# A change to a kernel

A Trainium2 kernel in raw Bass. Each change is traced through the code before it is run; then its result is given, and at the end why.

## The inputs

From the reference program:

~~~python
D_MODEL = 1024
BATCH = 1
SEQ = 256
DEPTH = 1
N_META = 16
BLOCK = 128
PREFIX = BLOCK
N_PAD = PREFIX - N_META
ATT_HEADS = 16
ATT_KV_HEADS = 2
ATT_GROUP = ATT_HEADS // ATT_KV_HEADS
ATT_HEAD_DIM = 64
WINDOW = 128
RET_HEADS = 4
RET_KEY_DIM = 128
RET_VALUE_DIM = 256
ATT_Q_W = ATT_HEADS * ATT_HEAD_DIM
ATT_KV_W = ATT_KV_HEADS * ATT_HEAD_DIM
RET_QK_W = RET_HEADS * RET_KEY_DIM
RET_V_W = RET_HEADS * RET_VALUE_DIM
GATE_W = 2 * D_MODEL
SPLIT_POINTS = (ATT_Q_W,
                ATT_Q_W + ATT_KV_W,
                ATT_Q_W + 2 * ATT_KV_W,
                ATT_Q_W + 2 * ATT_KV_W + RET_QK_W,
                ATT_Q_W + 2 * ATT_KV_W + 2 * RET_QK_W,
                ATT_Q_W + 2 * ATT_KV_W + 2 * RET_QK_W + RET_V_W,
                ATT_Q_W + 2 * ATT_KV_W + 2 * RET_QK_W + 2 * RET_V_W)
IN_WIDTH = ATT_Q_W + 2 * ATT_KV_W + 2 * RET_QK_W + 2 * RET_V_W + GATE_W
N_EXPERTS = 32
TOP_K = 4
D_FF = 1024
SWIGLU_ALPHA = 1.702
SWIGLU_LIMIT = 7.0
EPS = 1e-5
def setup_inputs(seed: int = 0) -> dict:
    key = jax.random.key(seed)
    ks = jax.random.split(key, 20)
    f32 = jnp.float32
    nrm = lambda k, s, sc: jax.random.normal(k, s, f32) * sc
    return {
        "x": nrm(ks[0], (BATCH, SEQ, D_MODEL), 1.0),
        "meta_tokens": nrm(ks[1], (N_META, D_MODEL), 1.0),
        "mix_norm_gain": 1.0 + nrm(ks[2], (DEPTH, D_MODEL), 0.02),
        "w_in": nrm(ks[3], (DEPTH, D_MODEL, IN_WIDTH), D_MODEL ** -0.5),
        "q_norm_gain": 1.0 + nrm(ks[4], (DEPTH, ATT_HEAD_DIM), 0.02),
        "k_norm_gain": 1.0 + nrm(ks[5], (DEPTH, ATT_HEAD_DIM), 0.02),
        "attn_sinks": nrm(ks[6], (DEPTH, ATT_HEADS), 0.5),
        "w_attn_branch": nrm(ks[7], (DEPTH, ATT_Q_W, D_MODEL), ATT_Q_W ** -0.5),
        "w_ret_branch": nrm(ks[8], (DEPTH, RET_V_W, D_MODEL), RET_V_W ** -0.5),
        "w_out": nrm(ks[9], (DEPTH, D_MODEL, D_MODEL), D_MODEL ** -0.5),
        "ffn_norm_gain": 1.0 + nrm(ks[10], (DEPTH, D_MODEL), 0.02),
        "w_router": nrm(ks[11], (DEPTH, D_MODEL, N_EXPERTS), D_MODEL ** -0.5),
        "b_router": nrm(ks[12], (DEPTH, N_EXPERTS), 0.01),
        "w_gate_up": nrm(ks[13], (DEPTH, N_EXPERTS, D_MODEL, 2 * D_FF), D_MODEL ** -0.5),
        "b_gate_up": nrm(ks[14], (DEPTH, N_EXPERTS, 2 * D_FF), 0.01),
        "w_down": nrm(ks[15], (DEPTH, N_EXPERTS, D_FF, D_MODEL), D_FF ** -0.5),
        "b_down": nrm(ks[16], (DEPTH, N_EXPERTS, D_MODEL), 0.01),
    }
def setup_inputs(seed=0):
    import zlib
    import numpy as np
    out = dict(_drawn_inputs(seed))
    spreads = {}
    factors = {'q_norm_gain': 6.981,
     'k_norm_gain': 4.021,
     'b_router': 3.115,
     'b_gate_up': 8.0,
     'b_down': 8.0}
    for name, (base, spread) in spreads.items():
        noise = np.random.default_rng([zlib.crc32(name.encode()), seed]).standard_normal(out[name].shape)
        drawn = base * np.exp(spread * noise) if base else spread * noise
        out[name] = __import__('jax').numpy.asarray(drawn.astype(out[name].dtype))
    for name, factor in factors.items():
        out[name] = (out[name] * factor).astype(out[name].dtype)
    return out
~~~

## The kernel

This version passes the check below. Parts that the changes do not touch are left out, as marked.

~~~python
from contextlib import ExitStack
import numpy as np
import concourse.bass as bass
from concourse import mybir
F32 = mybir.dt.float32
I32 = mybir.dt.int32
U32 = mybir.dt.uint32
ALU = mybir.AluOpType
ACT = mybir.ActivationFunctionType
AX = mybir.AxisListType
P = 128
D = 1024
KC = D // P
META, TOK = 16, 256
ALL = META + TOK
BLK = 128
HEADS, DH = 16, 64
PAIRS = HEADS // 2
RH, RDK, RDV = 4, 128, 256
EXPERTS, TOPK, FF = 32, 4, 1024
# ... lines 21 to 25 left out
UCOL = 256
CAP = 64
# ... lines 28 to 37 left out
P1, P6, P7, P5, P3, P4, P2 = range(7)
# ... lines 39 to 72 left out
STEPS, UNIT_OF, FREE_AFTER = step_table()
AT = {c: i for i, c in enumerate(STEPS)}
# ... lines 75 to 80 left out
    at = 0
# ... lines 82 to 90 left out
    at = 0
# ... lines 92 to 100 left out
        at, n = CONST_COLS[name]
# ... lines 102 to 130 left out
def build(nc, xT, mix_w, consts, params, b_down, w_gate_up, w_down, out):
    with ExitStack() as ctx:
# ... lines 133 to 143 left out
        def cut(reg, at, shape, parts=P):
# ... lines 145 to 151 left out
        x_sb = cut(region(KC * ALL), 0, (KC, ALL))
# ... lines 153 to 167 left out
        gate_sb, e_out = cut(r_gate, 0, (2, 2 * TOK)), cut(r_gate, 0, (D,))
# ... lines 169 to 191 left out
        meta_pair = cut(r_p, 2 * TOK, (2 * META,))
# ... lines 193 to 197 left out
        sel, selw, selwT = cut(r_p, 0, (2, 2 * CAP)), cut(r_p, 256, (2, 2 * CAP)), cut(r_p, 512, (TOK,))
# ... lines 199 to 215 left out
        q_norm, q_rho, q_slope = (cut(small, 32 * i, (2, PAIRS, 2)) for i in range(3))
        v_tok = region(2)
        gain_rows = region(KC)
# ... lines 219 to 242 left out
        def quarter(h, n=QUARTER):
            return slice(QUARTER * h, QUARTER * h + n)
# ... lines 245 to 249 left out
        gain_split, gain_by_half = (cut(r_rq, 16 * EXPERTS + KC * i, (2, KC // 2)) for i in range(2))
        slopes = const("slopes").rearrange("p (b j x) -> p b j x", b=2, x=2)
        ps = ctx.enter_context(nc.psum_tensor("ps", [P, 8, 512], F32))
        PROJ, SCORE, PT_META, PT, PV = 0, 2, 4, 5, 7
        COUNT, WT, LOGIT = 2, 6, 3
        GATE, UP, DOWN, ADD, Y = 0, 2, 4, 6, 4
        folded, folded_sq = ps[:, COUNT, TOK:TOK + 2 * EXPERTS], ps[:, PROJ, 0:2]
        totals = ps[:, UP + 1, TOK:TOK + EXPERTS]
        add_ps = ps[:, ADD:ADD + 2, :].rearrange("p b (c t) -> p b c t", t=TOK)
# ... lines 259 to 266 left out
        early_in, params_in, late_in, bdown_in = sem("early_in"), sem("params_in"), sem("late_in"), sem("bdown_in")
# ... lines 268 to 274 left out
        proj_done, proj_read = sem("proj_done"), sem("proj_read")
        k_sq, k_stat, k_root = sem("k_sq"), sem("k_stat"), sem("k_root")
        k_ready, v_turned, v_ready = sem("k_ready"), sem("v_turned"), sem("v_ready")
        q_sq, q_stat, q_root, q_ready = sem("q_sq"), sem("q_stat"), sem("q_root"), sem("q_ready")
# ... lines 279 to 293 left out
        rows_ready = sem("rows_ready")
# ... lines 295 to 303 left out
        bias_split, bias_in, added = sem("bias_split"), sem("bias_in"), sem("added")
# ... lines 305 to 310 left out
        summed, stored = sem("summed"), sem("stored")
# ... lines 312 to 320 left out
            return landed[u % NP], 16 * (u // NP + 1)
        def unit_weights(u):
            return unit_place(u).rearrange("p (k n) -> p k n", k=KC)
        u_norm = ring[:, 10].rearrange("p (k t) -> p k t", k=KC)
        w_sums = ring[:, 6:9].rearrange("p i (j k n) -> p i j k n", j=2, k=HALF)
        u_sums = ring[:, 9].rearrange("p (s k t) -> p s k t", s=4, k=HALF)
        y_sums = ring[:, 11].rearrange("p (s k t) -> p s k t", s=4, k=HALF)
        in_tmp, in_p, in_att, in_norm = r_tmp[:, 1024:], r_p[:, 7 * TOK:], r_att, ring[:, 10]
        def partial(n):
            return cut((in_tmp, in_tmp, in_tmp, in_p, in_p, in_p, in_att, in_att, in_att, in_norm)[n], 0, (4, TOK))
        def gated(n):
            return cut({7: in_att, 9: in_norm}[n], 1024, (2, 2 * TOK))
        def value_chunk(i):
            return ring[:, 11, VALUE_AT + i * ALL:VALUE_AT + (i + 1) * ALL] if i < 7 else tmp[:, 0, VALUE_AT:VALUE_AT + ALL]
        def value_columns(i, first, n):
            of, at = (ring[:, 11], VALUE_AT + i * ALL) if i < 7 else (tmp[:, 0], VALUE_AT)
            return of[:, at + first:at + first + n]
        def tile_operand(kind):
            of = u_norm if kind in ("rg", "ga", "gr") else attT
            return yT if kind == "wr" else of.rearrange("p k (b t) -> p k b t", b=2)
        def tile_sums(kind):
            return y_sums if kind in ("wa", "wr") else u_sums
        def tile_weights(n):
            u = UNIT_OF[TILES[n] + (0,)]
# ... lines 345 to 385 left out
        def _(sp):
            for h in range(2):
                sp.dma_start(x_sb[:, 4 * h:4 * h + 4], xT[:, 4 * h:4 * h + 4]).then_inc(x_in[h], 16)
# ... lines 389 to 417 left out
            def behind_values():
                sp.wait_ge(proj_done, AT[("rv", KC - 1)] + 1)
# ... lines 420 to 426 left out
            def behind_attention():
                sp.wait_ge(proj_read, AT[("wa", 1, P2)] + 1)
                first_unit(1)
            def behind_sums():
                sp.wait_ge(proj_done, AT[("gr", 1, P4)] + 1)
                first_unit(2)
            def first_units():
                sp.wait_ge(proj_done, AT[("wr", 1, P4)] + 1)
                first_unit(3)
                sp.wait_ge(proj_done, AT[("wr", 1, P2)] + 1)
# ... lines 437 to 471 left out
            def last_down_units(m, odd, lap, first_q, pieces):
                for n in range(4):
# ... lines 474 to 477 left out
                    if n == 3 and pieces == 2:
                        for jj in range(2):
                            part = slice(jj * D, (jj + 1) * D)
                            sp.dma_start(dst[:, :, part], src[:, :, part]).then_inc(tail_landed[jj], 16)
# ... lines 482 to 484 left out
            for u in range(1, NU):
                if u in early_units:
                    early_units[u]()
                if u == NP:
                    sp.wait_ge(bias_split, 1)
                    to = param("b_gate_up").rearrange("p (j n) -> p j n", j=4)
                    for a in range(4):
                        for j in range(4):
                            sp.dma_start(to[QUARTER * a:QUARTER * (a + 1), j], b_gu_by_row[j:P:4, a]).then_inc(bias_in, 16)
                    for a in range(2):
                        for j in range(2):
                            sp.dma_start(gain_by_half[64 * a:64 * (a + 1), j], gain_split[j:P:2, a]).then_inc(bias_in, 16)
# ... lines 497 to 503 left out
            over = sp.value_load(over_i[0:1, :], min_val=0, max_val=48)
            last_m = sp.compute_val(over + 14)
            with sp.Fori(2, last_m, 2) as m:
                lap_0 = sp.compute_val(m & 15)
                lap_1 = sp.compute_val((m + 1) & 15)
                lap_2 = sp.compute_val((m + 2) & 15)
                pair_units(m, 0, lap_1, lap_0)
                pair_units(m + 1, 1, lap_2, lap_1)
# ... lines 512 to 521 stand in the diff
            def project(c, halfway=None, features=range(KC), final=True):
                kind, i = STEPS[c]
                u = UNIT_OF[kind, i]
                if features[0] == 0:
                    if c == 0:
                        pe.wait_ge(first_landed, 16)
                    elif CHUNKS[2 * u] == (kind, i):
                        pe.wait_ge(*unit_landed(u))
                    if READ_AHEAD[c]:
                        pe.wait_ge(proj_read, READ_AHEAD[c])
                half = CHUNKS[2 * u:2 * u + 2].index((kind, i))
                w = unit_weights(u)
                for k in features:
# ... lines 535 to 540 left out
                    else:
                        rhs = u_sb[:, k, META:ALL]
                    columns = ALL if kind in ("k", "v", "rk", "rv") else TOK
                    last = mm(ps[:, PROJ + BANK[c], 0:columns], w[:, k, half * P:(half + 1) * P], rhs,
                              start=(k == 0), stop=(final and k == features[-1]), skip_group_check=True)
                return last
            def multiply(kind, t, g):
                c, n, u = AT[kind, t, g], TILES.index((kind, t)), UNIT_OF[kind, t, g]
# ... lines 549 to 551 left out
                if g == P1:
                    pe.wait_ge(*unit_landed(u))
                    if kind in ("rg", "ga", "gr"):
                        pe.wait_ge(u_normal, 1)
                    elif kind == "wa":
                        pe.wait_ge(att_read, PAIRS)
# ... lines 558 to 560 left out
                elif g == P6:
                    pe.wait_ge(x_summed, {"rg": 1, "ga": 1, "gr": 1, "wa": 2, "wr": 3}[kind])
# ... lines 563 to 576 left out
                pe.wait_ge(proj_read, READ_AHEAD[c])
                for k in range(HALF):
                    last = mm(ps[:, PROJ + BANK[c], 0:UCOL], left[:, k], right[:, k], start=(k == 0), stop=(k == HALF - 1),
# ... lines 580 to 590 left out
            def mix_stats():
                for k in range(KC):
                    if k == 4:
                        for _ in range(2):
                            mm(ps[:, PROJ + 1, 0:TOK], one_in[:, 0:P], one_in, start=True, stop=True)
# ... lines 596 to 598 left out
                    last = mm(ps[QUARTER * a:QUARTER * (a + 1), SCORE, 0:ALL], one_in[:, 0:QUARTER], xsq[:, k], start=(k < 4),
                              stop=(k >= 4), skip_group_check=True)
                last.then_inc(part_stat, 1)
            def mix_stats_folded():
                pe.wait_ge(part_copied, 1)
                mm(ps[:, SCORE, 0:ALL], one_in[:, 0:P], r_mix, start=True, stop=True).then_inc(mix_stat, 1)
                pe.wait_ge(landed[0], 16)
            def mix_roots_by_token():
                pe.wait_ge(mix_root, 1)
                pe.wait_ge(early_in, 16)
                for b in range(2):
                    last = mm(ps[:, PV, 32 + b:33 + b], root[0:1, META + b * BLK:META + (b + 1) * BLK],
                              ones[0:1, 0:1], start=True, stop=True)
                last.then_inc(mix_stat, 1)
            def q_stats(g):
# ... lines 614 to 617 left out
                for a in range(4):
                    last = mm(ps[quarter(a), PV, g * TOK:(g + 1) * TOK], con[:, at:at + QUARTER], q_squares[:, a],
# ... lines 620 to 629 left out
            def scores(j):
                if j == 0:
                    pe.wait_ge(proj_read, AT[("rq", 0)])
# ... lines 633 to 635 left out
                heads = (slice(0, DH), slice(DH, P))
                for x, f in enumerate(heads):
                    near = slice(BLK, ALL) if x == 0 else slice(0, B1K)
                    mm(ps[:, SCORE + x, 0:B1K], qT[f, j, 0:BLK], k_two[f, near], start=True, stop=True)
                for x, f in enumerate(heads):
                    last = mm(ps[:, SCORE + x, B1K:SCW], qT[f, j, BLK:TOK], k_two[f, :], start=True, stop=True)
                last.then_inc(scored, 1)
            def turn_probs(j):
# ... lines 644 to 648 left out
                keys = ((0, 2 * B1K + BLK, 2 * B1K), (B1K + META, 2 * B1K + B2K + META, 2 * B1K + B2K + B1K))
                for x in range(2):
                    for c, at in enumerate(keys[x]):
                        last = turn(ps[:, PT + x, c * BLK:(c + 1) * BLK], prob[:, j % 2, at:at + BLK], ident)
                last.then_inc(turned, 1)
            def attend(j):
                if j == 0:
                    pe.wait_ge(v_ready, 1)
                    pe.wait_ge(q_root, 2)
# ... lines 658 to 660 left out
                mm(ps[:, PV, 0:TOK], v_meta, probT_meta, start=True, stop=False, skip_group_check=True)
                heads = (slice(0, DH), slice(DH, P))
                for x, f in enumerate(heads):
                    mm(ps[f, PV, 0:TOK], v_kv[:, 0, f], probT[:, 3 * x:3 * x + 2], start=False, stop=False,
                       skip_group_check=True)
                for x, f in enumerate(heads):
                    last = mm(ps[f, PV, BLK:TOK], v_kv[:, 1, f], probT[:, 3 * x + 2], start=False, stop=True,
                              skip_group_check=True)
                last.then_inc(att_done, 1)
            def turn_value(i):
                bank = PT_META + i % 2
                if i == 0:
                    pe.wait_ge(zeros_set, 2)
                    pe.wait_ge(proj_read, AT[("rv", 2 * RH - 1)] + 1)
# ... lines 675 to 678 left out
                turn(ps[:, bank, 2 * P:3 * P], value_columns(i, META + BLK, BLK), ident).then_inc(rv_turned, 1)
            def ret_scores(h):
                if h == 0:
                    pe.wait_ge(score_read, PAIRS)
# ... lines 683 to 729 left out
            mm(ps[:, PT + 1, 0:ALL], const("heads2"), sq[:, 0, 0:ALL], start=True, stop=True).then_inc(k_stat, 1)
            pe.wait_ge(proj_read, AT[("v", 0)] + 1)
            turn(ps[0:QUARTER, PT_META, 0:P], meta_pair, ident)
            turn(ps[:, PT, 0:P], tmp[:, 1, META:META + BLK], ident)
            turn(ps[:, PT, P:2 * P], tmp[:, 1, META + BLK:ALL], ident).then_inc(v_turned, 1)
# ... lines 735 to 812 left out
            multiply("wr", 1, P6)
# ... lines 814 to 824 left out
            def route(g, n):
                pe.wait_ge(router_gained, 1)
                pe.wait_ge(proj_read, AT[("out", 4 * g + n - 1)] + 1)
                for i in range(n):
                    mm(ps[EXPERTS * i:EXPERTS * (i + 1), LOGIT, 0:TOK], w_rt[:, 4 * g + i], x_sb[:, 4 * g + i, META:ALL],
                       start=(g == 0), stop=(g == 1 or i == 3), skip_group_check=True)
                pe.wait_ge(h_sq, 4 * g + n)
                for i in range(n):
                    last = mm(ps[EXPERTS * i:EXPERTS * (i + 1), COUNT, 0:TOK], ones[:, 0:EXPERTS], hsq[:, i],
# ... lines 834 to 838 left out
            project(AT[("out", 0)], None, early, False)
            pe.wait_ge(merged_ready, 8)
            turn_merged(SCORE, (4, 5), (0,))
            project(AT[("out", 1)], None, early, False)
            pe.wait_ge(merged_copied, 5)
            for k in range(2):
                project(AT[("out", k)], None, late).then_inc(proj_done, 1)
            for k in range(2, KC):
                whole(AT[("out", k)], route_seventh if k == 7 else None)
                if k == 5:
                    route(0, 4).then_inc(routed, 1)
            def h_of(k, t):
                return x_sb[:, k, META + t * P:META + (t + 1) * P]
# ... lines 852 to 857 left out
            for t in range(2):
                mm(folded_sq[:, t:t + 1], part_sq[:, t * P:(t + 1) * P], fold[:, 0:1], start=(t == 0), stop=False,
                   skip_group_check=True)
            pe.wait_ge(logit_read, 1)
            for t in range(2):
                mm(folded[:, t * EXPERTS:(t + 1) * EXPERTS], part_logit[:, t * P:(t + 1) * P], fold, start=(t == 0),
                   stop=False, skip_group_check=True)
            pe.wait_ge(h_sq, KC)
            for t in range(2):
                last = mm(folded_sq[:, t:t + 1], hsq[:, 3, t * P:(t + 1) * P], ones[:, 0:1], start=False, stop=True,
                          skip_group_check=True)
            last.then_inc(h_folded, 1)
            pe.wait_ge(proj_read, NS)
            for t in range(2):
                last = mm(folded[:, t * EXPERTS:(t + 1) * EXPERTS], h_of(KC - 1, t), w_rt[:, KC - 1],
# ... lines 873 to 877 left out
            mm(ps[:, COUNT, 0:2 * EXPERTS], const("tri"), chosen.rearrange("p t e -> p (t e)"), start=True, stop=False,
               skip_group_check=True)
            mm(ps[:, COUNT, EXPERTS:2 * EXPERTS], ones, chosen[:, 0], start=False, stop=True,
               skip_group_check=True).then_inc(counted, 1)
            for t in range(2):
                last = mm(totals, ones, chosen[:, t], start=(t == 0), stop=(t == 1))
            last.then_inc(totalled, 1)
            def gather_rows(bank, k, at=None):
                bank, at = (bank + k // 4, k % 4) if at is None else (bank, at)
                for t in range(2):
                    last = mm(ps[:, bank, at * P:(at + 1) * P], u2tok[:, t, k * P:(k + 1) * P], sel[:, t],
# ... lines 889 to 896 left out
            halves = (slice(0, CAP), slice(CAP, 2 * CAP))
# ... lines 898 to 901 left out
            def gate_up_both(j, home, columns, bank=GATE, second_half=None, last_of_pair=False):
# ... lines 903 to 906 left out
                for b in range(4):
# ... lines 908 to 914 left out
                    for x, half in enumerate(halves):
                        at = x * 2048 + b * 512
                        rows = split_place(x, b * 512, b * 512 + 512) if home is None else w[:, at:at + 512]
                        last = mm(ps[half, bank + b], columns(j)[:, half], rows, start=(j == 0), stop=(j == 7))
# ... lines 919 to 921 left out
            def gate_up(i, where, columns, second_half):
                w = [landed_unit(where(2 * i + x)) for x in range(2)]
                for jj in range(2):
                    j = 2 * i + jj
                    for b in range(4):
# ... lines 927 to 929 left out
                        for x, half in enumerate(halves):
                            last = mm(ps[half, GATE + b], columns[:, j, half], w[x][:, at:at + 512],
# ... lines 932 to 934 left out
            def turn_hidden(n):
                pe.wait_ge(gates_copied, n + 1)
                pe.wait_ge(ups_copied, n + 1)
                for c in range(16):
                    last = turn(ps[:, GATE + c // 4, (c % 4) * P:(c % 4 + 1) * P], gu_raw[:, c], ident)
                last.then_inc(gu_turned, 1)
            def turn_weighted(m, before=None):
# ... lines 942 to 944 left out
                elif not isinstance(m, int):
                    pe.wait_ge(added, 4 * m - 5 if before is None else before)
                for t in range(2):
                    last = turn(ps[:, ADD, t * P:(t + 1) * P], selw[:, t], ident)
                last.then_inc(selw_turned, 1)
            def down_step(w, g, j, b, x):
                k = 4 * g + j
                return mm(ps[halves[x], DOWN + b], e_act[:, k, halves[x]], w[:, j * D + b * 512:j * D + (b + 1) * 512],
                          start=(k == 0), stop=(k == 7))
            def down(g, w):
                for b in range(2):
                    for j in range(4):
                        for x in range(2):
                            last = down_step(w[x], g, j, b, x)
                            if b == 1 and j == 3:
                                last.then_inc(dn_used, 1)
                    if g == 1 and b == 0:
                        last.then_inc(first_half, 1)
            def add_back_last(m, first):
                for b in range(4):
                    pe.wait_ge(eout_ready, 2 * m + 1 + b // 2)
                    for c in range(2):
# ... lines 967 to 974 stand in the diff
                        for x in range(2):
                            k = 4 * g + 2 * i + jj
                            at = 2048 * x + 1024 * jj + 512 * b
                            last = mm(ps[halves[x], DOWN + b], e_act[:, k, halves[x]], w[:, at:at + 512],
                                      start=(k == 0), stop=(k == 7))
                    if b == 0 and k == 7:
                        last.then_inc(first_half, 1)
                if 1 in rows:
                    last.then_inc(dn_used, 1)
            def add_back(m):
# ... lines 985 to 987 left out
                for b in range(4):
                    if not (first_sum and b < 2):
                        pe.wait_ge(added, 4 * m + b - 5)
                    for c in range(2):
                        at = (2 * b + c) * P
                        if first_sum:
                            mm(add_ps[:, b % 2, c], b_dn[:, at:at + P], wgtT, start=True, stop=False)
                            mm(add_ps[:, b % 2, c], e_out_0[:, at:at + P], selwT_0, start=False, stop=False)
                        last = mm(add_ps[:, b % 2, c], e_out[:, at:at + P], selwT, start=not first_sum, stop=True)
                    last.then_inc(summed, 1)
            def gather_some(bank, chunks, arrived):
                for at, c in enumerate(chunks):
# ... lines 1000 to 1038 left out
            def pair(m, odd=None, last_pair=False):
# ... lines 1040 to 1070 left out
                if not last_pair:
                    pe.wait_ge(sel_ready, m + 3)
                    pe.wait_ge(gate_read, m + 2)
                    gather(GATE)
# ... lines 1075 to 1085 left out
            last_m = pe.compute_val(over + 14)
            with pe.Fori(2, last_m, 2) as m:
                pair(m, 0)
                pair(m + 1, 1)
            pair(last_m, 0, True)
            pe.wait_ge(act_ready, last_m + 2)
            pe.wait_ge(eout_ready, 2 * last_m + 2)
            for n in range(3):
                down_both(landed_unit(place(last_m + 1, n, 1)), n // 2, n % 2)
                if n == 1:
                    turn_weighted(last_m + 1, 4 * last_m - 4)
            w = place(last_m + 1, 3, 1)[0]
# ... lines 1098 to 1100 left out
            pe.wait_ge(selwT_ready, last_m + 2)
            add_back_last(last_m + 1, False)
        @block.scalar
        def _(act):
            A = nc.scalar.activation
            act.dma_start(par[:, 0:KC], params[:, 0:KC]).then_inc(gain_in, 16)
            for h in range(2):
                act.wait_ge(x_in[h], 16)
                A(xsq[:, 4 * h:4 * h + 4], x_sb[:, 4 * h:4 * h + 4], ACT.Square).then_inc(squared, 1)
# ... lines 1110 to 1118 left out
            act.wait_ge(proj_read, 1)
            A(sq[:, 0, 0:ALL], tmp[:, 0, 0:ALL], ACT.Square).then_inc(k_sq, 1)
            def query(j):
                c = AT[("q", j)]
# ... lines 1123 to 1128 left out
                act.wait_ge(proj_read, c)
                A(qT[:, j], ps[:, PROJ + BANK[c], 0:TOK], ACT.Copy, scale=param("q_gain")).then_inc(proj_read, 1)
            act.dma_start(con[:, N_CONST_EARLY:N_CONST], consts[:, N_CONST_EARLY:N_CONST]).then_inc(late_in, 16)
# ... lines 1132 to 1150 left out
            for b in range(2):
                A(q_norm[:, b].rearrange("p (g a) x -> p g a x", g=2),
                  ps[:, PT_META].rearrange("p (g b a x) -> p b g a x", g=2, b=2, a=4)[:, b, :, :, 0:2], ACT.Sqrt,
                  bias=v_tok[:, b:b + 1]).then_inc(q_root, 1)
# ... lines 1155 to 1174 left out
            def first_product(kind, t):
                c = AT[kind, t, P1]
                act.wait_ge(proj_done, c + 1)
                act.wait_ge(proj_read, c)
                A(partial(TILES.index((kind, t)))[:, 0], ps[:, PROJ + BANK[c], 0:UCOL], ACT.Copy).then_inc(proj_read, 1)
            def gate(kind, t):
                act.wait_ge(proj_read, AT[kind, t, P2] + 1)
# ... lines 1182 to 1192 left out
            act.wait_ge(proj_read, AT[("rg", 1, P2)] + 1)
# ... lines 1194 to 1236 left out
            for k in range(KC):
# ... lines 1238 to 1242 left out
                act.wait_ge(proj_read, AT[("out", k)] + 1)
                A(hsq[:, k % 4], x_sb[:, k, META:ALL], ACT.Square).then_inc(h_sq, 1)
# ... lines 1245 to 1259 left out
            def raw_gate(n, bank=GATE):
# ... lines 1261 to 1269 left out
            def down_read(m):
                to = e_out_0 if isinstance(m, int) else e_out
# ... lines 1272 to 1275 left out
            def weights_read(m):
                to = selwT_0 if isinstance(m, int) else selwT
                act.wait_ge(selw_turned, m + 1)
                A(to, ps[:, ADD, 0:TOK], ACT.Copy).then_inc(selwT_ready, 1)
            act.wait_ge(pairs_ready, 1)
            over = act.value_load(over_i[0:1, :], min_val=0, max_val=48)
            last_m = act.compute_val(over + 14)
# ... lines 1283 to 1289 left out
            with act.Fori(1, last_m) as m:
# ... lines 1291 to 1294 left out
            raw_gate(last_m + 1)
            gate_sigmoid(last_m + 1)
            weights_read(last_m)
            down_read(last_m)
            weights_read(last_m + 1)
            down_read(last_m + 1)
        @block.vector
        def _(dve):
            V = nc.vector
            steps = [0]
            def link(ins):
                steps[0] += 1
                ins.then_inc(vec_step, 1)
                dve.wait_ge(vec_step, steps[0])
            dve.wait_ge(gain_in, 16)
            for h in range(2):
                dve.wait_ge(x_in[h], 16)
                for k in range(4 * h, 4 * h + 4):
                    last = V.tensor_scalar(u_sb[:, k], x_sb[:, k], param("mix_gain")[:, k:k + 1], None, ALU.mult)
                last.then_inc(gained, 1)
            dve.wait_ge(mix_root, 1)
            V.reciprocal(r_mix, root).then_inc(mix_r, 1)
            dve.wait_ge(mix_r, 1)
            def evict(c, dst):
                n = dst.shape[-1]
                dve.wait_ge(proj_done, c + 1)
                V.tensor_tensor(dst, ps[:, PROJ + BANK[c], 0:n], r_mix[:, ALL - n:ALL], ALU.mult).then_inc(proj_read, 1)
            evict(0, tmp[:, 0, 0:ALL])
            dve.wait_ge(proj_done, 2)
            dve.wait_ge(zeros_set, 1)
            for x, f in enumerate((slice(0, DH), slice(DH, P))):
                V.tensor_tensor(meta_pair[f, x * META:(x + 1) * META], ps[f, PROJ + 1, 0:META], r_mix[f, 0:META], ALU.mult)
            evict(1, tmp[:, 1, 0:ALL])
            dve.wait_ge(k_root, 1)
            dve.wait_ge(proj_read, 2)
            link(V.reciprocal(root, root))
            dve.wait_ge(params_in, 16)
            for to, part, f in ((0, slice(B1K, ALL), slice(0, DH)), (BLK, slice(META, B1K), slice(0, DH)),
                                (2 * BLK, slice(0, META), slice(0, DH)), (0, slice(0, ALL), slice(DH, P))):
                n = part.stop - part.start
                last = V.scalar_tensor_tensor(k_two[f, to:to + n], tmp[f, 0, part], param("k_gain")[f], root[f, part],
                                              ALU.mult, ALU.mult)
            last.then_inc(k_ready, 1)
            V.tensor_tensor(w_rt, w_rt, param("ffn_gain").rearrange("p (k o) -> p k o", o=1).to_broadcast([P, KC, EXPERTS]),
                            ALU.mult).then_inc(router_gained, 1)
            def sums_of(x, to):
                a11, a12, a21, a22 = x[:, 0:HALF, 0], x[:, HALF:KC, 0], x[:, 0:HALF, 1], x[:, HALF:KC, 1]
                link(V.tensor_tensor(to[:, 0], a21, a22, ALU.add))
                link(V.tensor_tensor(to[:, 1], to[:, 0], a11, ALU.subtract))
                V.tensor_tensor(to[:, 2], a11, a21, ALU.subtract)
                V.tensor_tensor(to[:, 3], a12, to[:, 1], ALU.subtract).then_inc(x_summed, 1)
            V.tensor_tensor(u_norm, u_sb[:, :, META:ALL],
                            r_mix[:, META:ALL].rearrange("p (o t) -> p o t", o=1).to_broadcast([P, KC, TOK]),
                            ALU.mult).then_inc(u_normal, 1)
            dve.wait_ge(u_normal, 1)
            sums_of(tile_operand("ga"), u_sums)
            def sum_weights(n, part):
                b11, b12, b21, b22 = tile_weights(n)
                t1, t2_t4, t3 = weight_sums(n)
                if part == 0:
                    u = UNIT_OF[TILES[n] + (P1,)]
                    dve.wait_ge(*unit_landed(u))
                    dve.wait_ge(*unit_landed(u + 1))
                    if n >= 3:
                        dve.wait_ge(proj_done, AT[TILES[n - 3] + (P2,)] + 1)
                    V.tensor_tensor(t1, b12, b11, ALU.subtract).then_inc(w_summed, 1)
                elif part == 1:
                    dve.wait_ge(w_summed, 3 * n + 1)
                    V.tensor_tensor(t2_t4, b22, t1, ALU.subtract).then_inc(w_summed, 1)
                else:
                    V.tensor_tensor(t3, b22, b12, ALU.subtract).then_inc(w_summed, 1)
            def last_sum(n):
                dve.wait_ge(proj_done, AT[TILES[n] + (P6,)] + 1)
                t2_t4 = weight_sums(n)[1]
                V.tensor_tensor(t2_t4, tile_weights(n)[2], t2_t4, ALU.subtract).then_inc(last_summed, 1)
            def place_of(c):
                kind, i = STEPS[c]
                return {"rq": rqT, "rk": rkT}[kind][:, i] if kind != "rv" else value_chunk(i)
            def bias_scores(i):
                dve.wait_ge(scored, i + 1)
                for x in range(2):
                    for b, (lo, hi) in enumerate(((0, B1K), (B1K, SCW))):
                        at = ALIBI_AT[b][x]
                        last = V.scalar_tensor_tensor(prob_of(i, b)[:, x], const("alibi")[:, at:at + hi - lo],
                                                      q_slope[:, b, i, x:x + 1], ps[:, SCORE + x, lo:hi],
                                                      ALU.mult, ALU.add)
                last.then_inc(score_read, 1)
                dve.wait_ge(score_read, i + 1)
                V.tensor_reduce(s_max[:, 0], prob_of(i, 0), AX.X, ALU.max)
                link(V.tensor_reduce(s_max[:, 1], prob_of(i, 1), AX.X, ALU.max))
                link(V.tensor_tensor(s_max, s_max, q_rho[:, :, i], ALU.mult))
                sink = sinks[:, i:i + 1].to_broadcast([P, 2, 2])
                link(V.tensor_tensor(s_max, s_max, sink, ALU.max))
                if i >= 1:
                    dve.wait_ge(exped, i)
                V.tensor_scalar(s_neg, s_max, -1.0, None, ALU.mult)
                V.tensor_tensor(s_sink, sink, s_max, ALU.subtract).then_inc(biased, 1)
            def normalise(i):
                dve.wait_ge(exped, i + 1)
                link(V.tensor_tensor(s_den, s_sum, s_esink, ALU.add))
                link(V.reciprocal(s_rec, s_den))
                for x in range(2):
                    for b in range(2):
# ... lines 1398 to 1422 stand in the diff
            def combine(kind, t, g):
                c, n = AT[kind, t, g], TILES.index((kind, t))
                one, two, three, four = (partial(n)[:, i] for i in range(4))
                part = (rg_tok if kind == "rg" else merged_tok)[:, :, t * 2 * UCOL:(t + 1) * 2 * UCOL]
                to = gate_sb if kind in ("ga", "gr") else gated(n) if kind == "wr" else part
                b = ps[:, PROJ + BANK[c], 0:UCOL]
                dve.wait_ge(proj_read, c)
                dve.wait_ge(proj_done, c + 1)
                if g == P1:
                    last = V.tensor_copy(one, b)
                elif g == P6:
                    last = V.tensor_tensor(two, one, b, ALU.add)
                elif g == P7:
                    last = V.tensor_tensor(three, two, b, ALU.add)
                elif g == P5:
                    V.tensor_tensor(quadrant(to, g), three, b, ALU.add)
                    last = V.tensor_tensor(four, two, b, ALU.add)
                else:
                    last = V.tensor_tensor(quadrant(to, g), {P3: four, P4: three, P2: one}[g], b, ALU.add)
                last.then_inc(proj_read, 1)
                if g in (P5, P3, P4, P2) and kind in ("wa", "wr"):
                    dve.wait_ge(gate_sig, t + 1 if kind == "wa" else t + 3)
                    dve.wait_ge(proj_read, c + 1)
                    q = quadrant(to, g)
                    link(V.tensor_tensor(q, q, quadrant(gate_sb, g), ALU.mult))
# ... lines 1448 to 1453 stand in the diff
                dve.wait_ge(rscored, h + 1)
                V.tensor_tensor(rs[:, h, 0:TOK], ps[:, SCORE, 0:TOK], decay[:, h], ALU.mult)
                V.tensor_tensor(rs[:, h, TOK:TOK + BLK], ps[:, SCORE, TOK:TOK + BLK], decay[:, h, 0:BLK],
                                ALU.mult).then_inc(rscore_read, 1)
                if h == 0:
                    dve.wait_ge(meta_scored, 1)
                    V.tensor_tensor(rs_meta, ps[:, SCORE + 1, 0:TOK], decay_meta, ALU.mult).then_inc(meta_read, 1)
            def gate_retention(h):
                dve.wait_ge(sig_done, h + 1)
                f = slice(h * RDV, (h + 1) * RDV)
                V.tensor_tensor(rg_tok[:, :, f], rg_tok[:, :, f], sig_rg[:, :, f], ALU.mult).then_inc(rg_gated, 1)
            def ret_out(h):
                bank = (SCORE, SCORE + 1, PT + 1, PV)[h]
                dve.wait_ge(rg_gated, h + 1)
                for b in range(2):
                    g = rg_tok[:, b, h * RDV:(h + 1) * RDV]
# ... lines 1470 to 1477 stand in the diff
            combine("rg", 0, P5)
            combine("rg", 0, P3)
            sum_weights(1, 1)
            combine("rg", 0, P4)
            sum_weights(1, 2)
            combine("rg", 0, P2)
            combine("rg", 1, P1)
            read_ret_scores(0)
            combine("rg", 1, P6)
            last_sum(1)
            combine("rg", 1, P7)
            read_ret_scores(1)
            sum_weights(2, 0)
            combine("rg", 1, P5)
            combine("rg", 1, P3)
            read_ret_scores(2)
            sum_weights(2, 1)
            combine("rg", 1, P4)
            read_ret_scores(3)
            sum_weights(2, 2)
            combine("rg", 1, P2)
            combine("ga", 0, P1)
            combine("ga", 0, P6)
            last_sum(2)
            combine("ga", 0, P7)
            dve.wait_ge(att_read, PAIRS)
            dve.wait_ge(rv_turned, 2 * RH - 1)
            sums_of(tile_operand("wa"), y_sums)
            combine("ga", 0, P5)
            sum_weights(3, 0)
            combine("ga", 0, P3)
            sum_weights(3, 1)
            combine("ga", 0, P4)
            sum_weights(3, 2)
            gate_retention(0)
            combine("ga", 0, P2)
            for h in range(1, RH):
                gate_retention(h)
            for n in range(3, 10):
# ... lines 1517 to 1520 left out
                combine(kind, t, P6)
                last_sum(n)
                combine(kind, t, P7)
                if n == 4:
                    dve.wait_ge(ret_root, 1)
                    link(V.reciprocal(ret_recs, ret_roots))
                    ret_out(0)
                if n < 9:
                    sum_weights(n + 1, 0)
                combine(kind, t, P5)
                if n == 4:
                    ret_out(1)
                combine(kind, t, P3)
                if n == 6:
                    dve.wait_ge(proj_done, AT[("wa", 1, P3)] + 1)
                    dve.wait_ge(y_copied, RH)
                    sums_of(yT, y_sums)
                if n < 9:
                    sum_weights(n + 1, 1)
                combine(kind, t, P4)
                if n < 9:
                    sum_weights(n + 1, 2)
                combine(kind, t, P2)
            def merge(c):
# ... lines 1545 to 1547 left out
                h = x_sb[:, i, META:ALL]
                V.tensor_tensor(h, h, b, ALU.add).then_inc(proj_read, 1)
            for c in range(AT[("out", 0)], NS):
                if c == AT[("out", KC - 1)]:
# ... lines 1552 to 1555 left out
            V.reciprocal(r_tok, root_tok).then_inc(h_r, 1)
            dve.wait_ge(h_r, 1)
            dve.wait_ge(logit_folded, 1)
            for t in range(2):
                last = V.scalar_tensor_tensor(logits[:, t], folded[:, t * EXPERTS:(t + 1) * EXPERTS], r_tok[:, t:t + 1],
                                              param("b_router"), ALU.mult, ALU.add)
            link(last)
            for t in range(2):
                last = V.max(top8[:, t], logits[:, t])
            link(last)
            dve.wait_ge(lowest_set, 1)
            link(V.tensor_copy(best[:, :, 0:TOPK], top8[:, :, 0:TOPK]))
            for t in range(2):
                last = V.match_replace(marked[:, t], best[:, t], padded[:, t], -LOWEST)
            link(last)
            V.tensor_tensor(chosen, marked[:, :, 0:EXPERTS], logits, ALU.not_equal).then_inc(chosen_ready, 1)
            V.tensor_scalar(neg_top, top8[:, :, 0], -1.0, None, ALU.mult).then_inc(top_ready, 1)
# ... lines 1573 to 1575 left out
            link(V.scalar_tensor_tensor(posm, pos, 1.0, chosen, ALU.add, ALU.mult))
# ... lines 1577 to 1583 left out
            def weigh(m, lap, rnd):
# ... lines 1585 to 1592 left out
                V.tensor_tensor(over, over, w.rearrange("p t (x o) -> p t x o", o=1).to_broadcast([P, 2, 2, CAP]),
                                ALU.mult).then_inc(selw_ready, 1)
            def gained_columns(to, of, first):
                n = to.shape[1]
                return V.tensor_tensor(to, of.rearrange("p (c s) -> p c s", s=2 * CAP),
                                       gain_rows[:, first:first + n].rearrange("p (c o) -> p c o", o=1).to_broadcast([P, n, 2 * CAP]),
                                       ALU.mult)
# ... lines 1600 to 1604 left out
            def hidden(n, lap, raw=GATE):
                def link(ins, k):
                    ins.then_inc(vec_step, 1)
                    dve.wait_ge(vec_step, 2 * n + step0 + k)
                def biased(out, bank, half, sem_read, sem_value):
                    for b in range(2):
                        bias = b_gu[:, 2 * half + b, bass.ds(2 * lap, 2)].rearrange("p x (k s) -> p k x s", s=1)
                        last = V.tensor_tensor(out[:, 4 * b:4 * b + 4].rearrange("p k (x s) -> p k x s", x=2),
                                               ps[:, bank + b].rearrange("p (k x s) -> p k x s", k=4, x=2),
                                               bias.to_broadcast([P, 4, 2, CAP]), ALU.add)
# ... lines 1615 to 1618 left out
                              ps[:, raw + 2:raw + 4].rearrange("p g (f j) -> p g j f", j=4)).then_inc(ups_copied, 1)
                dve.wait_ge(gu_turned, n + 1)
                biased(e_gate, GATE, 0, gate_read, n + 1)
                V.tensor_scalar(e_gate, e_gate, LIMIT, None, ALU.min).then_inc(gate_ready, 1)
                biased(e_up, UP, 1, up_biased, n + 1)
                link(V.tensor_scalar(e_up, e_up, LIMIT, -LIMIT, ALU.min, ALU.max), 1)
                link(V.scalar_tensor_tensor(e_up, e_up, 1.0, e_gate, ALU.add, ALU.mult), 2)
                dve.wait_ge(sig_ready, n + 1)
                if not (isinstance(n, int) and n == 0):
# ... lines 1628 to 1638 stand in the diff
                    select((m + 2) & 15, ((m + 2) >> 4) & 3)
                hidden(m + 1, (m + 1) & 15)
                if not last_pair:
                    columns_read(m + 2, xeT, GATE)
                    add_up(4 * m - 4)
            select(0, 0)
            for i, chunks in enumerate(((0, 1), (1, 2), (2, 4))):
                dve.wait_ge(half_gathered, i + 1)
# ... lines 1647 to 1652 left out
            link(V.tensor_tensor(wgt, wgt, chosen, ALU.mult))
            link(V.tensor_reduce(wsum, wgt, AX.X, ALU.add))
            link(V.reciprocal(wrec, wsum))
            V.tensor_scalar(wgt[:, 0], wgt[:, 0], wrec[:, 0:1], None, ALU.mult)
            V.tensor_scalar(wgt[:, 1], wgt[:, 1], wrec[:, 1:2], None, ALU.mult).then_inc(wgt_ready, 1)
            dve.wait_ge(max_read, 1)
            link(V.tensor_scalar(n_over, n_max, float(CAP), 16.0, ALU.is_gt, ALU.mult))
            for r in (2, 3):
                link(V.tensor_scalar(n_tmp, n_max, float(r * CAP), 16.0, ALU.is_gt, ALU.mult))
                link(V.tensor_tensor(n_over, n_over, n_tmp, ALU.add))
# ... lines 1663 to 1668 left out
            last_m = dve.compute_val(over + 14)
# ... lines 1670 to 1675 left out
            V.tensor_scalar(xeT_1_last, ps[:, DOWN + 3, 3 * P:4 * P], gain_rows[:, 7:8], None, ALU.mult).then_inc(xe_ready, 1)
# ... lines 1677 to 1680 left out
            columns_read(2, xeT, GATE)
            with dve.Fori(1, last_m) as m:
                pair(m, False)
            pair(last_m, True)
            dve.wait_ge(selw_turned, last_m + 1)
            weigh(last_m + 1, 15, ((last_m + 1) >> 4) & 3)
            add_up(4 * last_m - 4, True)
def _chunk_columns():
    q, kv, rq, rv = HEADS * DH, 2 * DH, RH * RDK, RH * RDV
    base = {"q": 0, "k": q, "v": q + kv, "rq": q + 2 * kv}
    base["rk"] = base["rq"] + rq
    base["rv"] = base["rk"] + rq
    base["rg"] = base["rv"] + rv
    base["ga"] = base["rg"] + rv
    base["gr"] = base["ga"] + D
    a = np.arange(DH)
    def columns(kind, i):
        if kind == "q":
            return np.concatenate([i * DH + a, (i + PAIRS) * DH + a])
        return base[kind] + i * P + np.arange(P)
    return columns
def kernel(**inputs):
# ... lines 1703 to 1709 left out
    rows = np.concatenate([np.concatenate([j * DH + np.arange(DH), (j + PAIRS) * DH + np.arange(DH)])
                           for j in range(PAIRS)])
    full = {"wa": a["w_attn_branch"][0][rows], "wr": a["w_ret_branch"][0], "out": a["w_out"][0]}
    mix_w = np.empty((NU, P, KC, UCOL), np.float32)
    for c, (kind, i) in enumerate(CHUNKS):
# ... lines 1715 to 1719 left out
    params = np.concatenate([
        by_feature(a["mix_norm_gain"][0]), by_feature(a["ffn_norm_gain"][0]),
        np.tile(a["q_norm_gain"][0], 2)[:, None], np.tile(a["k_norm_gain"][0], 2)[:, None],
        np.broadcast_to(a["attn_sinks"][0].reshape(2, PAIRS).T.reshape(1, HEADS), (P, HEADS)),
# ... lines 1724 to 1738 left out
~~~

## The check

Each version is built for the chip and then run in the instruction-level simulator with its race detector on. The run must end, and the outputs must be finite and agree with the reference within bounds. A version can fail by a data race, a semaphore race, a deadlock, NaN or inf, wrong values, a read of memory that it has not written, or a refusal by the build. The simulator fills memory that was never written with NaN and refuses most reads of bytes that still belong to an earlier tile.

## Change 1, to the kernel above

~~~diff
--- before.py
+++ after.py
@@ -512,10 +512,10 @@
             last_gate_up_units(last_m)
             last_down_units(last_m, 0, 14, 8, 1)
             last_down_units(last_m + 1, 1, 15, 0, 2)
-            for b in range(4):
-                sp.wait_ge(added, 4 * last_m - 3 + b)
-                sp.dma_start(out[:, 2 * b:2 * b + 2], x_sb[:, 2 * b:2 * b + 2, META:ALL]).then_inc(stored, 16)
-            sp.wait_ge(stored, 64)
+            for i, part in enumerate((slice(0, 2), slice(2, 4), slice(4, 6), slice(6, 7), slice(7, 8))):
+                sp.wait_ge(added, 4 * last_m - 3 + i)
+                sp.dma_start(out[:, part], x_sb[:, part, META:ALL]).then_inc(stored, 16)
+            sp.wait_ge(stored, 80)
         @block.tensor
         def _(pe):
             mm, turn = nc.tensor.matmul, nc.tensor.transpose
@@ -967,8 +967,8 @@
                         at = (2 * b + c) * P
                         last = mm(ps[:, GATE + b, c * TOK:(c + 1) * TOK], e_out[:, at:at + P], selwT, start=first and c == 0,
                                   stop=not first, skip_group_check=True)
-                    if not first:
-                        last.then_inc(summed, 1)
+                        if not first and (c == 1 or b == 3):
+                            last.then_inc(summed, 1)
             def down_both(w, g, i, rows=(0, 1)):
                 for b in range(2):
                     for jj in rows:
@@ -1398,25 +1398,6 @@
                         v = prob_of(i, b)[:, x]
                         last = V.tensor_scalar(v, v, s_rec[:, b, x:x + 1], None, ALU.mult)
                 last.then_inc(prob_ready, 1)
-            evict_first = AT[("rq", 0)]
-            dve.wait_ge(proj_read, evict_first)
-            dve.wait_ge(bias_in, 16 * 20)
-            V.tensor_copy(gain_rows.rearrange("p (i j) -> p j i", j=2), gain_by_half).then_inc(rows_ready, 1)
-            dve.wait_ge(rows_ready, 1)
-            for i in range(PAIRS):
-                c = AT[("rq", 0)] + 2 * i
-                evict(c, place_of(c))
-                if i == 0:
-                    dve.wait_ge(q_root, 2)
-                    V.reciprocal(q_rho, q_norm).then_inc(q_ready, 1)
-                    dve.wait_ge(q_ready, 1)
-                    dve.wait_ge(late_in, 16)
-                    link(V.tensor_tensor(q_slope, q_norm, slopes, ALU.mult))
-                bias_scores(i)
-                evict(c + 1, place_of(c + 1))
-                normalise(i)
-                if i in (4, 5, 6):
-                    sum_weights(0, i - 4)
             def quadrant(of, g):
                 b, lo = {P5: (1, UCOL), P3: (0, UCOL), P4: (1, 0), P2: (0, 0)}[g]
                 return of[:, b, lo:lo + UCOL]
@@ -1448,6 +1429,28 @@
                     if kind == "wr":
                         m = quadrant(part, g)
                         V.tensor_tensor(m, m, q, ALU.add).then_inc(merged_ready, 1)
+            evict_first = AT[("rq", 0)]
+            dve.wait_ge(proj_read, evict_first)
+            dve.wait_ge(bias_in, 16 * 20)
+            V.tensor_copy(gain_rows.rearrange("p (i j) -> p j i", j=2), gain_by_half).then_inc(rows_ready, 1)
+            dve.wait_ge(rows_ready, 1)
+            for i in range(PAIRS):
+                c = AT[("rq", 0)] + 2 * i
+                evict(c, place_of(c))
+                if i == 0:
+                    dve.wait_ge(q_root, 2)
+                    V.reciprocal(q_rho, q_norm).then_inc(q_ready, 1)
+                    dve.wait_ge(q_ready, 1)
+                    dve.wait_ge(late_in, 16)
+                    link(V.tensor_tensor(q_slope, q_norm, slopes, ALU.mult))
+                bias_scores(i)
+                evict(c + 1, place_of(c + 1))
+                if i == PAIRS - 1:
+                    combine("rg", 0, P1)
+                    combine("rg", 0, P6)
+                normalise(i)
+                if i in (4, 5, 6):
+                    sum_weights(0, i - 4)
             def read_ret_scores(h):
                 if h == 0:
                     dve.wait_ge(att_done, PAIRS)
@@ -1470,8 +1473,6 @@
                     last = V.scalar_tensor_tensor(g, ps[:, bank, b * RDV:(b + 1) * RDV], ret_recs[:, h, b:b + 1], g,
                                                   ALU.mult, ALU.mult)
                 last.then_inc(ret_ready, 1)
-            combine("rg", 0, P1)
-            combine("rg", 0, P6)
             last_sum(0)
             combine("rg", 0, P7)
             sum_weights(1, 0)
@@ -1628,11 +1629,15 @@
                     dve.wait_ge(dn_used, 4 * n)
                 V.tensor_tensor(e_act, e_up, e_sig, ALU.mult).then_inc(act_ready, 1)
             def add_up(groups, last=False):
-                for b in range(4):
+                for b in range(3 if last else 4):
                     dve.wait_ge(summed, groups + b + 1)
                     h = x_sb[:, 2 * b:2 * b + 2, META:ALL]
                     y = ps[:, GATE + b].rearrange("p (c t) -> p c t", c=2) if last else add_ps[:, b % 2]
                     V.tensor_tensor(h, h, y, ALU.add).then_inc(added, 1)
+                for c in range(2 if last else 0):
+                    dve.wait_ge(summed, groups + 4 + c)
+                    h = x_sb[:, 6 + c, META:ALL]
+                    V.tensor_tensor(h, h, ps[:, GATE + 3, c * TOK:(c + 1) * TOK], ALU.add).then_inc(added, 1)
             def pair(m, last_pair):
                 weigh(m, m & 15, (m >> 4) & 3)
                 if not last_pair:
~~~

### Trace

1. The hunks, in order.
- SP: four output stores become five, over chunks 0:2, 2:4, 4:6, 6:7, 7:8 of `x_sb`; waits on `added`; the final wait on `stored` goes from 64 to 80.
- PE `add_back_last`: the `summed` increment moves into the `c` loop, under `not first and (c == 1 or b == 3)`; banks `GATE + b`, with `GATE` = 0.
- DVE: the attention loop is removed from above `quadrant`.
- DVE: the same loop is put below `combine`, with `combine("rg", 0, P1)` and `combine("rg", 0, P6)` added between `evict(c + 1, ...)` and `normalise(7)`. It touches `proj_read`, `proj_done`, `partial(0)` and banks `PROJ + BANK[c]`.
- DVE: those two `combine` calls are removed from before `last_sum(0)`.
- DVE `add_up(last=True)`: three two-chunk adds, then two one-chunk adds from the halves of bank `GATE + 3`; `summed`, `added`.

2. Counts on `summed`. Let L be `last_m`. With `over` = 0, L = 14. The last DVE call is `add_up(4 * last_m - 4, True)`, so `groups` = 52, and the old code waited for 53, 54, 55, 56. In the new `add_back_last(last_m + 1, False)`:
- b=0: c=0 no increment, c=1 gives 53.
- b=1: c=1 gives 54.
- b=2: c=1 gives 55.
- b=3: c=0 gives 56, c=1 gives 57.

DVE waits for `groups + b + 1` = 53, 54, 55, then `groups + 4 + c` = 56, 57. Each value is reached. All increments sit on matmuls, and the Trainium skill, TensorE: Matmul & The Clock Gate, states that matmuls start and end in program order. So each value names one matmul. A call with `first` true makes no increment, before or after the change.

3. Counts on `added` and `stored`. Before the last `add_up`, `added` stands at 4L − 4 = 52, as the old first store wait `4 * last_m - 3` = 53 implies. The five adds raise it to 53, 54, 55, 56, 57. SP waits for `4 * last_m - 3 + i`:
- i=0: 53, chunks 0:2, written by add b=0.
- i=2: 55, chunks 4:6, written by add b=2.
- i=3: 56, chunk 6, written by add c=0.
- i=4: 57, chunk 7, written by add c=1.

Every store follows the add that writes its chunk. Five DMAs at 16 each give 80, and the only printed wait on `stored` is for the full 80. The other printed waits on `added` (`4 * m - 5` or, at the tail, `4 * last_m - 4` in `turn_weighted`, `4 * m + b - 5` in `add_back`) stay at or below 52 for the trips that use them.

4. Shapes and operands of the new lines. `x_sb[:, 6 + c, META:ALL]` is [128, 256], and `ps[:, GATE + 3, c * TOK:(c + 1) * TOK]` is [128, 256] fp32. The add has one PSUM input and one SBUF input on VectorE, which is legal. The stores `out[:, 6:7]` and `x_sb[:, 6:7, META:ALL]` have 128 partitions and one contiguous run of 256 words. Matmul (b=3, c) writes `e_out[:, at:at + P]` with `at` = (6 + c)·128 into columns c·256 onward, so chunk 6 + c meets the matching half. The matmul flags `start` and `stop` are unchanged.

5. Bank 3 at the tail. Can VectorE read bank 3 while TensorE still writes it? The sequence on PE for b=3 is:
- `pe.wait_ge(eout_ready, 2 * m + 1 + b // 2)`;
- matmul c=0 into `ps[:, 3, 0:256]`, raising `summed` to 56;
- matmul c=1 into `ps[:, 3, 256:512]`, raising `summed` to 57.

No wait stands between the two matmuls. On DVE, after add b=2, `dve.wait_ge(summed, groups + 4 + c)` with c=0 passes at 56, and the add reads `ps[:, 3, 0:256]` over all 128 partitions. Matmul c=1 writes the same bank over all 128 partitions, because `e_out[:, at:at + P]` gives 128 output rows. So all four quadrants are shared.

What could order the read and the write? The read waits only for 56, which matmul c=0 provides. The earlier DVE waits ask for at most 55. Matmul c=1 waits on `eout_ready` only, and no `added` wait appears in `add_back_last`. Neither direction has an edge. In the old code the single read of bank 3 waited for 56 placed on matmul c=1, so the bank was finished.

The Trainium skill, PSUM — Partial Sum Buffer, states that two engines on one bank and quadrant at once raise a collision even when their columns are disjoint, and that guards must go by bank and quadrant, not by address. On the chip, DVE may still be busy with adds b=0 to b=2 when matmul c=1 ends, which would hide the overlap in time. No semaphore guarantees that. The pair is an unordered TensorE write and VectorE read in bank 3.

6. Banks 0 to 2 and the second half of bank 3. Add b=0 reads bank 0 after 53, set on that bank's last matmul, while PE goes on to bank 1. The same holds for b=1 at 54 and b=2 at 55. Add c=1 reads `ps[:, 3, 256:512]` after 57, the final matmul. These four reads are ordered.

7. The moved loop. Between its old and new place stand only the definitions of `quadrant` and `combine`, which issue nothing. The move makes `combine` defined before its new use. No wait is lost: the block reappears whole. The real change in the DVE stream is that two combines now come before `normalise(7)`. `sum_weights(0, 0..2)` runs at i = 4, 5, 6, so it still precedes them, and `last_sum(0)` still follows them.

8. Can the two early combines block? `combine("rg", 0, P1)` waits for `proj_read` ≥ c and `proj_done` ≥ c + 1, with c = `AT["rg", 0, P1]`. `normalise(7)` raises `prob_ready` to 8. A cycle forms if PE issues `turn_probs(7)` before `multiply("rg", 0, P6)`, given that it needs `prob_ready`. The PE order (lines 735 to 812) and the head of `turn_probs` are left out, so this cannot be decided. The `proj_read` increments from DVE keep their order: evict(c + 1), then P1, then P6. The read of `one` in P6 follows `dve.wait_ge(proj_read, c)`, which covers the P1 copy.

9. Do the early writes to `partial(0)` hit live data? `partial(0)` is cut from `in_tmp = r_tmp[:, 1024:]`; P1 writes row 0 and P6 row 1, 256 words each. The places of `prob`, `probT` and `tmp` are in lines left out. Both before and after the change these writes follow `proj_done` for their step and carry no wait on `att_done`. The one ordering given up is `exped` ≥ 8 from `normalise(7)`, which matters only if `prob` lies in those 512 words; the printed lines do not show its place.

10. Weighing. Steps 2 to 4, 6 and 7 close on counts and quoted waits. Steps 8 and 9 depend on omitted lines and give no finding. Step 5 gives a fault that rests on printed lines alone: the read of `ps[:, GATE + 3, 0:TOK]` released at `summed` = 4L and the matmul into `ps[:, GATE + 3, TOK:2 * TOK]` share a bank with no ordering, on every value of `over`. The forecast is that the run reaches the tail and the race detector reports a PSUM bank conflict there. The remaining chance of a pass is that the detector judges by bytes, since the columns are disjoint.

Verdict before the run: it fails with a data race (chance of passing: 27 in 100).

### Result

The version failed with a data race.

~~~text
PsumBankConflict: PSUM bank conflict (core 0): DVE READ(ps) and the earlier PE WRITE(ps) both use PSUM bank 3, partitions 0-31, and nothing orders them: the earlier instruction is PE instruction #3070 and engine DVE is only synchronized with PE instructions through #3069.
Prior Instruction I-2779 :  PE Matmult out=[dt.float32@ps_set+1792:[[4096, 128], [1, 256]]] in=[dt.float32@arena_set+15168:[[28576, 128], [1, 256]], dt.float32@arena_set+9344:[[28576, 128], [1, 128]]] start_tensor_calc=False stop_tensor_calc=True tile_size=(128, 128) tile_position=(0, 0)  update:S[summed]++1
Current Instruction I-4259 : DVE TensorTensor wait:S[summed]>=R[DVE_tmp_4244] out=[dt.float32@arena_set+1648:[[28576, 128], [1, 256]]] in=[dt.float32@arena_set+1648:[[28576, 128], [1, 256]], dt.float32@ps_set+1536:[[4096, 128], [1, 256]]] op=AluOpType.add  update:S[added]++1
~~~

## Trying a fix

Step 5 found it: PE #3070 is matmul c=1 (`ps` offset 1792); the DVE add reading offset 1536 in bank 3 is synchronized only through #3069, matmul c=0. Both adds must wait for the second increment; the halves share the bank, and `add_up` alone needs mending.

~~~diff
--- before.py
+++ after.py
@@ -1636,5 +1636,5 @@
                     V.tensor_tensor(h, h, y, ALU.add).then_inc(added, 1)
                 for c in range(2 if last else 0):
-                    dve.wait_ge(summed, groups + 4 + c)
+                    dve.wait_ge(summed, groups + 5)
                     h = x_sb[:, 6 + c, META:ALL]
                     V.tensor_tensor(h, h, ps[:, GATE + 3, c * TOK:(c + 1) * TOK], ALU.add).then_inc(added, 1)
~~~

Both one-chunk adds now wait for `groups + 5`, 57 when `over` is 0, which only the last matmul into bank 3 supplies, so no write is left beside the reads. PE needs nothing from these adds, so no cycle arises. `added` still reaches 57 and `stored` 80. The split adds and stores stay. The failing run had already passed the moved combines; a hidden fault could only lie in the final stores or the values. Chance of passing: 93 in 100.

The patched version passed the check.

The run confirms the one-line patch, though not on a chip. It cures the fault: both one-chunk adds follow the last write to bank 3. It gives up the overlap of the first add with matmul c=1, and the increment for c=0 has no wait of its own. "Both adds must wait" is too strong: a wait on PE for the first one-chunk add before matmul c=1, or halves in different free banks, would also remove the conflict. "could only lie in the final stores or the values" omits the c=1 add, which came later too.

## Why change 1 failed

The deciding rule is in the Trainium skill, PSUM — Partial Sum Buffer: two engines must be ordered by bank and quadrant, and disjoint columns do not help. Before the change both matmuls stood as well, but the only increment for b=3 followed c=1, so the read met a finished bank. Where the two overlap, a chip would raise a collision error and the read would mostly get wrong data (not run).

The trace in hindsight. Step 5 decided it. Step 3's 52 for `added` was inferred from the old store wait, and its bound on the `add_back` waits rests on calls left out. Steps 8 and 9 rested on left-out lines; the patched version keeps both early `combine` calls and passes, so neither the cycle of step 8 nor a harmful overwrite of step 9 shows in the simulator. Step 9's "only if `prob` lies in those 512 words" was too narrow: `normalise` reads `s_sum` and `s_esink` behind the same wait on `exped`, and their places are not printed either. Step 10's doubt is settled: the detector judges by bank and quadrant, not by bytes.

To carry over. When a PSUM read is split so that part of a bank is read after an earlier semaphore value, check whether any matmul issued after the signalling one still writes that bank and quadrant without waiting for the read; disjoint columns give no protection.
